# A change to a kernel

A Trainium2 kernel in Tile for eight cores. Each change is traced through the code before it is run; then its result is given, and at the end why.

## The inputs

From the reference program:

~~~python
D_MODEL = 1024
BATCH = 1
SEQ = 512
DEPTH = 2
N_MIXERS = 2
HEAD_DIM = 64
N_HEADS = D_MODEL // HEAD_DIM
FOX_HEADS = N_HEADS
DSA_Q_HEADS = N_HEADS
DSA_KV_HEADS = 4
GROUP = DSA_Q_HEADS // DSA_KV_HEADS
IDX_HEADS = 8
IDX_DIM = 64
TOPK_MAX = 256
Q_BLOCK = 128
D_FF = 2816
CONV_WIDTH = 3
EPS = 1e-6
FORGET_BIAS = 3.0
N_FOX_LAYERS = (DEPTH + 1) // 2
N_DSA_LAYERS = DEPTH // 2
FOX_IN = 3 * FOX_HEADS * HEAD_DIM + FOX_HEADS
DSA_QW = DSA_Q_HEADS * HEAD_DIM
DSA_KVW = DSA_KV_HEADS * HEAD_DIM
DSA_SPLITS = [DSA_QW, DSA_QW + DSA_KVW, DSA_QW + 2 * DSA_KVW,
              DSA_QW + 2 * DSA_KVW + IDX_HEADS * IDX_DIM,
              DSA_QW + 2 * DSA_KVW + IDX_HEADS * IDX_DIM + IDX_DIM]
DSA_IN = DSA_SPLITS[-1] + IDX_HEADS
kernel_name = 'hybrid_fox_dsa_convffn'
_drawn_inputs = setup_float32
def setup_float32(seed: int = 0) -> dict:
    key = jax.random.key(0)
    ks = jax.random.split(key, 24)
    f32 = jnp.float32
    def dense(k, shape, fan_in, mult=1.0):
        return jax.random.normal(k, shape, f32) * (mult * fan_in ** -0.5)
    def gain(k, shape):
        return 1.0 + 0.02 * jax.random.normal(k, shape, f32)
    return {
        'x': jax.random.normal(ks[0], (BATCH, SEQ, D_MODEL), f32),
        'c': jax.random.normal(ks[1], (BATCH, D_MODEL), f32),
        'w_ada': dense(ks[2], (DEPTH, D_MODEL, 6 * D_MODEL), D_MODEL, 0.5),
        'b_ada': 0.01 * jax.random.normal(ks[3], (DEPTH, 6 * D_MODEL), f32),
        'g_norm_mix': gain(ks[4], (DEPTH, D_MODEL)),
        'g_norm_ffn': gain(ks[5], (DEPTH, D_MODEL)),
        'fox_w_in': dense(ks[6], (N_FOX_LAYERS, D_MODEL, FOX_IN), D_MODEL),
        'fox_b_f': FORGET_BIAS + 0.1 * jax.random.normal(ks[7], (N_FOX_LAYERS, FOX_HEADS), f32),
        'fox_g_q': gain(ks[8], (N_FOX_LAYERS, HEAD_DIM)),
        'fox_g_k': gain(ks[9], (N_FOX_LAYERS, HEAD_DIM)),
        'fox_w_out': dense(ks[10], (N_FOX_LAYERS, FOX_HEADS * HEAD_DIM, D_MODEL), FOX_HEADS * HEAD_DIM),
        'dsa_w_in': dense(ks[11], (N_DSA_LAYERS, D_MODEL, DSA_IN), D_MODEL),
        'dsa_g_q': gain(ks[12], (N_DSA_LAYERS, HEAD_DIM)),
        'dsa_g_k': gain(ks[13], (N_DSA_LAYERS, HEAD_DIM)),
        'dsa_g_kidx': gain(ks[14], (N_DSA_LAYERS, IDX_DIM)),
        'dsa_w_out': dense(ks[15], (N_DSA_LAYERS, DSA_QW, D_MODEL), DSA_QW),
        'ffn_w_up': dense(ks[16], (DEPTH, D_MODEL, 2 * D_FF), D_MODEL),
        'ffn_conv_w': dense(ks[17], (DEPTH, CONV_WIDTH, D_FF), CONV_WIDTH),
        'ffn_conv_b': 0.01 * jax.random.normal(ks[18], (DEPTH, D_FF), f32),
        'ffn_w_down': dense(ks[19], (DEPTH, D_FF, D_MODEL), D_FF),
    }
def setup_float32(seed=0):
    import zlib
    import numpy as np
    out = dict(_drawn_inputs(seed))
    spreads = {}
    factors = {'g_norm_ffn': 3.821,
     'fox_b_f': 28.328,
     'fox_g_q': 7.79,
     'fox_g_k': 6.145,
     'dsa_g_q': 33.493,
     'dsa_g_k': 31.774,
     'dsa_g_kidx': 10.534,
     'ffn_conv_b': 5.371}
    for name, (base, spread) in spreads.items():
        noise = np.random.default_rng([zlib.crc32(name.encode()), seed]).standard_normal(out[name].shape)
        drawn = base * np.exp(spread * noise) if base else spread * noise
        out[name] = __import__('jax').numpy.asarray(drawn.astype(out[name].dtype))
    for name, factor in factors.items():
        out[name] = (out[name] * factor).astype(out[name].dtype)
    return out
def setup_inputs():
    return {k: jnp.asarray(v).astype(jnp.bfloat16) for k, v in setup_float32(0).items()}
~~~

## The kernel

This version passes the check below. Parts that the changes do not touch are left out, as marked.

~~~python
import numpy as np
import ml_dtypes
import concourse.bass as bass
from concourse import mybir
from concourse.kernels.custom_comms.mesh import tile_mesh_allgather_device, tile_mesh_alltoall_device
G = [list(range(8))]
ALL8 = ("core_a", "core_b", "hbm")
BF = mybir.dt.bfloat16
FH = mybir.dt.float16
F32 = mybir.dt.float32
ACT = mybir.ActivationFunctionType
ALU = mybir.AluOpType
AX = mybir.AxisListType
# ... lines 14 to 31 left out
def _constants():
# ... lines 33 to 37 left out
    triu = (r[:, None] <= r[None, :]).astype(np.float32)
    causal = np.where(r[None, :] > r[:, None], NEG, 0.0)
    idst = ((r[:, None] % 64) == (r[None, :] % 64)).astype(np.float32)
    k = np.arange(512)
    khi, klo = (k // 2 * 2).astype(np.float32), (k % 2).astype(np.float32)
    krow = np.zeros((128, 512), np.float32)
# ... lines 44 to 46 left out
    arow = np.zeros((128, 8 * 128), np.float32)
# ... lines 48 to 68 left out
def kernel(tc, ins, outs):
    nc = tc.nc
    out = outs[0]
    V, S, T, PE = nc.vector, nc.scalar, nc.gpsimd, nc.tensor
# ... lines 73 to 78 left out
    FM = ((0, 128), (128, 128), (256, 96))
    from contextlib import ExitStack
    with ExitStack() as es:
        es.enter_context(tc.manual_schedule(engines={mybir.EngineType.PE, mybir.EngineType.Activation, mybir.EngineType.DVE, mybir.EngineType.SP}))
        cp = es.enter_context(tc.sbuf_pool(name="cst", bufs=1))
        wk = es.enter_context(tc.sbuf_pool(name="wk", bufs=2))
        pa = es.enter_context(tc.psum_pool(name="pa", bufs=6))
        pb = es.enter_context(tc.psum_pool(name="pb", bufs=2))
        def T1(shape, dt, name, tag=None, bufs=None):
            if tag is None:
                return cp.tile(shape, dt, name=name)
            return cp.tile(shape, dt, name=name, tag=tag, bufs=bufs or 1)
        def EX(name, shape=(128, 8, 256), dt=FH):
            return T1(list(shape), dt, name, "ex", 4)
        def gather(out_, in_, stream, pattern="R p f -> S p R f"):
            tile_mesh_allgather_device(tc, out_, in_, pattern, replica_groups=G, stream=stream)
        def PA():
            return pa.tile([128, 512], F32, name="pa", tag="pa")
        def PB(dt=FH):
            return pb.tile([128, 1024], dt, name="pb", tag="pb")
        cc0 = T1([128, 1], BF, "cc0")
        S.dma_start(out=cc0[:], in_=ins["c"][:, :].rearrange("o p -> p o"))
        vr = T1([128, 128], BF, "vr")
        S.dma_start(out=vr[0:96, :], in_=ins["b_ada"][:, :].rearrange("l (g p) -> (l g) p", p=128))
        S.dma_start(out=vr[96:112, :], in_=ins["g_norm_mix"][:, :].rearrange("l (g p) -> (l g) p", p=128))
        S.dma_start(out=vr[112:128, :], in_=ins["g_norm_ffn"][:, :].rearrange("l (g p) -> (l g) p", p=128))
# ... lines 105 to 117 left out
        wfox = T1([128, 8, 386], BF, "wfox", "w6")
# ... lines 119 to 127 left out
        gr = T1([5, 2, 64], BF, "gr")
        for n, k in enumerate(["fox_g_q", "fox_g_k", "dsa_g_q", "dsa_g_k", "dsa_g_kidx"]):
            nc.sync.dma_start(out=gr[n:n + 1, :, :], in_=ins[k][0:1, :].unsqueeze(1).to_broadcast([1, 2, 64]))
        cvr = T1([8, 352], BF, "cvr")
        nc.sync.dma_start(out=cvr[0:6, :], in_=ins["ffn_conv_w"][:, :, :].rearrange("l t f -> (l t) f"))
        nc.sync.dma_start(out=cvr[6:8, :], in_=ins["ffn_conv_b"][:, :])
        xo = T1([128, 4, 128], BF, "xo")
        wfo = T1([128, 8, 128], BF, "wfo", "wo")
        wff = [T1([128, 8 * 704 + 3072], BF, "wff0")]
        wup, wdn = [], []
        wds = T1([128, 8, 2120], BF, "wds")
        ka = T1([128, 1536], BF, "ka")
        cmt = T1([128, 256], F32, "cmt")
        onef = T1([8, 128], F32, "onef")
        V.memset(onef[:], 1.0)
        epsc = T1([128, 2], F32, "epsc")
        V.memset(epsc[:, 0:1], 1e-6)
# ... lines 145 to 151 stand in the diff
        def gate(t):
            V.memset(t, 0.0)
        def tables(name):
            S.preload_act_table_set(name)
        def load_rest_ada():
            gate(wada[0:1, 0, 2048:2049])
            for n in range(2):
                nc.sync.dma_start(out=wada[:, 0, 2048 + 2048 * n:4096 + 2048 * n], in_=ins["w_ada"][0, :, 2048 + 2048 * n:4096 + 2048 * n])
# ... lines 160 to 163 left out
        def load_ffn(l):
            wup.append(wff[l][:, 0:5632].rearrange("p (c n) -> p c n", c=8))
            wdn.append(wff[l][:, 5632:8704].rearrange("p (j n) -> p j n", j=3))
            gate(wup[l][0:1, 0, 0:1])
            src = ins["ffn_w_up"][l].rearrange("(c p) n -> p c n", p=128)
            nc.sync.dma_start(out=wup[l][:, :, 0:352], in_=src[:, :, bass.ds(spid * 352, 352)])
            nc.sync.dma_start(out=wup[l][:, :, 352:704], in_=src[:, :, bass.ds(spid * 352 + 2816, 352)])
            nc.sync.dma_start(out=wdn[l][:, 0:2, :], in_=ins["ffn_w_down"][l, 0:256, :].rearrange("(j p) n -> p j n", p=128))
            nc.sync.dma_start(out=wdn[l][0:96, 2, :], in_=ins["ffn_w_down"][l, 256:352, :])
        dsrc = ins["dsa_w_in"][0].rearrange("(c p) n -> p c n", p=128)
        def load_dsa1():
            gate(wds[0:1, 0, 1024:1025])
            for n in range(2):
                nc.sync.dma_start(out=wds[:, 4 * n:4 * n + 4, 1024:2120], in_=dsrc[:, 4 * n:4 * n + 4, 1024:2120])
            for b in range(2):
                nc.sync.dma_start(out=cmt[64 * b:64 * b + 64, :], in_=d_cm[bass.ds(spid * 64, 64), b * 256:(b + 1) * 256])
        selw = []
        def load_dsa2():
            gate(wds[0:1, 0, 0:1])
            selw.extend([T1([128, 128], F32, "sela", "f32a"), T1([128, 128], F32, "selb", "f32b")])
            for n in range(2):
                nc.sync.dma_start(out=wds[:, 4 * n:4 * n + 4, 0:1024], in_=dsrc[:, 4 * n:4 * n + 4, 0:1024])
# ... lines 186 to 188 left out
        wdo = T1([128, 8, 128], BF, "wdo", "wo")
        osrc = ins["dsa_w_out"][0].rearrange("(j b i d) n -> b d j i n", j=2, b=2, i=4, d=64)
        def load_late():
            wff.append(T1([128, 8 * 704 + 3072], BF, "wff1", "w24"))
# ... lines 193 to 197 left out
        idh, oneh, blkh, stk = fh[:, 0:128], fh[:, 128:256], fh[:, 256:384], fh[:, 384:448]
        idb, oneb, triu, caus, idst = (bf[:, n * 128:(n + 1) * 128] for n in range(5))
        krow, arow = ka[:, 0:512], ka[:, 512:1536]
        def mm(o, l, r, start=True, stop=True):
            return PE.matmul(o, lhsT=l, rhs=r, start=start, stop=stop)
        cs = T1([128, 1], F32, "cs")
        S.activation(out=cs[:], in_=cc0[:], func=ACT.Silu)
# ... lines 205 to 207 left out
        V.tensor_tensor(out=cc[:, 1:2], in0=cs[:], in1=cc[:, 0:1], op=ALU.subtract)
        mod = T1([128, 96], F32, "mod")
# ... lines 210 to 250 left out
        V.scalar_tensor_tensor(out=a0[:], in0=mod[:, 8:16], scalar=1.0, in1=vec[:, 96:104], op0=ALU.add, op1=ALU.mult)
# ... lines 252 to 255 left out
        hT = T1([128, 8, 512], FH, "hT", "hh")
        qn = T1([128, 512], FH, "qn", "qn")
        kn = T1([128, 512], FH, "kn", "kn")
        vf = T1([128, 4, 128], FH, "vf")
        fl = T1([128, 4, 2], F32, "fl")
        pvv = [PA(), PA()]
        def fox_proj(c):
            for t in range(4):
                mm(pvv[t // 2][:, (t % 2) * 256:(t % 2) * 256 + 130], hT[:, c, t * 128:(t + 1) * 128], wfox[:, c, 256:386], c == 0 and t % 2 == 0, c == 7 and t % 2 == 1)
        for c in range(8):
            pt = PA()
            for t in range(4):
                mm(pt[:, t * 128:t * 128 + 128], xn[t][:, c * 128:(c + 1) * 128], dg0[:, t, :])
            if c % 2 == 0:
                S.activation(out=hT[:, c, :], in_=pt[:], func=ACT.Identity, scale=a0[:, c:c + 1], bias=mod[:, c:c + 1])
            else:
                V.tensor_scalar(out=hT[:, c, :], in0=pt[:], scalar1=a0[:, c:c + 1], scalar2=mod[:, c:c + 1], op0=ALU.mult, op1=ALU.add)
            if c >= 3:
# ... lines 274 to 312 stand in the diff
        lf = T1([128, 4, 2], F32, "lf")
        le = T1([128, 4, 2], F32, "le")
        V.scalar_tensor_tensor(out=le[:], in0=fl[:], scalar=-1.0, in1=fl[:], op0=ALU.mult, op1=ALU.max)
# ... lines 316 to 353 stand in the diff
                sm = wk.tile([128, 1], F32, name="sm", tag="sm", bufs=6)
                S.activation(out=p[:, 0:n], in_=ps[:, 0:n], func=ACT.Exp, bias=nm[:], accum_out=sm[:])
                st[i].update(p=p, sm=sm, n=n)
            def b(i):
                n = st[i]["n"]
                pt = PB()
                for kb in range(n // 128):
                    PE.transpose(pt[:, kb * 128:kb * 128 + 128], st[i]["p"][:, kb * 128:kb * 128 + 128], idh)
                pT = wk.tile([128, 512], FH, name="pT", tag="pT", bufs=3)
                if i % 2 == 0:
                    V.tensor_copy(pT[:, 0:n], pt[:, 0:n])
                else:
                    S.copy(out=pT[:, 0:n], in_=pt[:, 0:n])
                rc = wk.tile([128, 1], F32, name="rc", tag="rc", bufs=4)
                V.reciprocal(out=rc[:], in_=st[i]["sm"][:])
                st[i].update(pT=pT, rc=rc)
            po, ob = [None], [None]
            def c(i):
                hf = i % 2
                if hf == 0:
                    po[0] = PA()
                    ob[0] = wk.tile([128, 128], FH, name="ob", tag="ob", bufs=2)
                nk = st[i]["n"] // 128
                for kb in range(nk):
                    mm(po[0][:, 64 * hf:64 * hf + 64], st[i]["pT"][:, kb * 128:kb * 128 + 128], vtile(items[i], kb), kb == 0, kb == nk - 1)
                V.tensor_scalar(out=ob[0][:, 64 * hf:64 * hf + 64], in0=po[0][:, 64 * hf:64 * hf + 64], scalar1=st[i]["rc"][:], scalar2=None, op0=ALU.mult)
                st[i]["ob"] = ob[0]
            def d(i):
# ... lines 382 to 401 stand in the diff
            t, h = it
# ... lines 403 to 410 stand in the diff
            if t % 2 == 1:
                gather(og[t // 2][:], oT[:, (t - 1) * 128:(t + 1) * 128], "AB"[t // 2])
        own = T1([128, 2, 6], F32, "own")
        gown = T1([128, 4], F32, "gown")
        aown = T1([128, 4], F32, "aown")
        shf = T1([128, 2, 8], FH, "shf")
        cup = T1([128, 2, 6], F32, "cup")
        xT = T1([128, 512], F32, "xT0", "xT", 3)
        def own_mods(l):
            V.tensor_copy(own[:, l, :], mod[:, l * 48:l * 48 + 48].rearrange("p (g r) -> p g r", r=8)[:, :, bass.ds(vpid, 1)].rearrange("p g r -> p (g r)"))
            V.scalar_tensor_tensor(out=aown[:, l:l + 1], in0=own[:, l, 1:2], scalar=1.0, in1=gown[:, l:l + 1], op0=ALU.add, op1=ALU.mult)
            V.scalar_tensor_tensor(out=aown[:, 2 + l:3 + l], in0=own[:, l, 4:5], scalar=1.0, in1=gown[:, 2 + l:3 + l], op0=ALU.add, op1=ALU.mult)
            V.tensor_copy(shf[:, l, :], mod[:, l * 48 + 24:l * 48 + 32])
        def shift_up(l):
            ps = PA()
            for n in range(6):
                o, w = FM[n % 3]
                o += 352 * (n // 3)
                for c in range(8):
                    mm(ps[0:w, n:n + 1], wup[l][:, c, o:o + w], shf[:, l, c:c + 1], c == 0, c == 7)
            V.tensor_copy(cup[:, l, 0:2], ps[:, 0:2])
            V.tensor_copy(cup[0:96, l, 2:3], ps[0:96, 2:3])
            V.tensor_copy(cup[:, l, 3:5], ps[:, 3:5])
            V.tensor_copy(cup[0:96, l, 5:6], ps[0:96, 5:6])
        late = {}
# ... lines 436 to 441 stand in the diff
            V.tensor_copy(xT[:], pt[:, 0:512])
            V.tensor_copy(gown[:], vec[:, 96:128].rearrange("p (g r) -> p g r", r=8)[:, :, bass.ds(vpid, 1)].rearrange("p g r -> p (g r)"))
# ... lines 444 to 452 stand in the diff
        def norm_send(xt, a_col, hf, name):
            u = wk.tile([128, 256], FH, name="u", tag="u", bufs=2)
            V.tensor_scalar(out=u[:], in0=xt[:, HF[hf]], scalar1=a_col, scalar2=None, op0=ALU.mult)
            sq = wk.tile([128, 256], BF, name="sqb", tag="sqb", bufs=2)
# ... lines 457 to 477 stand in the diff
                self.asb = []
                for j in range(3):
                    asb = T1([128, 514], FH, f"asb{l}{j}", f"asb{j}")
                    V.memset(asb[:, 0:2], 0.0)
                    self.asb.append(asb)
                self.at = T1([128, 3, 512], FH, f"at{l}", "at")
# ... lines 484 to 491 stand in the diff
                o += 352 * g
                ps = PA()
# ... lines 494 to 516 stand in the diff
                sl = wk.tile([128, 256], FH, name="sl", tag="sl", bufs=3)
                S.activation(out=sl[0:w, :], in_=acc[0:w, :], func=ACT.Silu, bias=cvt[0:w, j, 6 + l:7 + l])
# ... lines 519 to 532 stand in the diff
                        for j, (o, w) in enumerate(FM):
                            mm(ps[:, 256 * u:256 * u + 256], wdn[self.l][0:w, j, s_ * 128:(s_ + 1) * 128], self.at[0:w, j, HF[hf]], j == 0, j == 2)
                    dst = self.yp[hf][:, 2 * s2:2 * s2 + 2, :].rearrange("p a b -> p (a b)")
                    if s2 % 2 == 0:
                        S.copy(out=dst, in_=ps[:])
                    else:
                        V.tensor_copy(dst, ps[:])
                self.yr[hf] = EX(f"yr{self.l}{hf}")
                tile_mesh_alltoall_device(tc, self.yr[hf][:], self.yp[hf][:], replica_groups=G, stream="AB"[hf])
            def total(self, hf, xt, xnew):
                ps = PA()
                for r in range(8):
                    mm(ps[:, 0:256], idh, self.yr[hf][:, r, :], r == 0, r == 7)
                resid(ps[:, 0:256], xt, xnew, own[:, self.l, 5:6], hf)
# ... lines 547 to 592 stand in the diff
                mm(ps[:, 0:256], wki[:, c, :], h[:, c, HF[hf]], c == 0, c == 7)
            return ps
        def keys(hf):
            ps = PA()
            for j in range(2):
                for c in range(8):
                    mm(ps[:, j * 256:j * 256 + 256], wds[:, c, 1024 + j * 128:1024 + (j + 1) * 128], h[:, c, HF[hf]], c == 0, c == 7)
            return ps
        def values(hf):
            ps = PA()
            for u in range(2):
# ... lines 604 to 621 stand in the diff
        ho = [hod[:, c, 0, :] for c in range(8)]
        pki = index_keys(1)
        normheads(pki[:, 0:256], kin[:, 256:512], gains[:, 4:5], 256)
        qiT = T1([128, 4, 64], FH, "qiT")
        ps = PA()
        for m in range(4):
            for c in range(8):
                mm(ps[:, m * 64:m * 64 + 64], wds[:, c, 1536 + m * 128:1536 + (m + 1) * 128], ho[c], c == 0, c == 7)
        S.copy(out=qiT[:].rearrange("p m q -> p (m q)"), in_=ps[:, 0:256])
        ps = PA()
        for c in range(8):
            mm(ps[:, 0:8], hod[:, c, :, :].rearrange("p b q -> p (b q)"), wds[:, c, 2112:2120], c == 0, c == 7)
# ... lines 634 to 638 left out
        wsel = T1([128, 4, 64], FH, "wsel")
        for m in range(4):
            V.tensor_scalar(out=wsel[:, m, :], in0=stk, scalar1=w2[:, m:m + 1], scalar2=None, op0=ALU.mult)
        rel = T1([128, 4, 512], FH, "rel", "w6")
        for m in range(4):
            ps = PA()
            for b in range(2):
                sl_ = slice(64 * b, 64 * b + 64)
                mm(ps[sl_, :], qiT[sl_, m, :], kin[sl_, :])
            if m % 2 == 0:
                S.activation(out=rel[:, m, :], in_=ps[:], func=ACT.Relu)
            else:
                V.tensor_scalar(out=rel[:, m, :], in0=ps[:], scalar1=0.0, scalar2=None, op0=ALU.max)
        psc = PA()
# ... lines 653 to 658 stand in the diff
        V.tensor_tensor(out=sc0[:], in0=psc[:, 0:256], in1=cmt[:], op=ALU.add)
        scw = T1([128, 256], F32, "scw")
        top = T1([128, 128], F32, "top")
        qn1 = T1([128, 8, 64], FH, "qn1", "qn")
        def rounds(lo, hi):
            for r in range(lo, hi):
                cur = sc0 if r == 0 else scw
                V.max(out=top[:, r * 8:(r + 1) * 8], in_=cur[:])
# ... lines 667 to 675 stand in the diff
                t = j * 4 + i
                for c in range(8):
# ... lines 678 to 687 stand in the diff
        ab = T1([128, 128], F32, "ab")
        V.tensor_copy(ab[:], ps[:, 0:128])
        mx = T1([128, 128], F32, "mx")
        V.tensor_tensor(out=mx[:], in0=ps[:, 128:256][:, ::-1], in1=ab[:], op=ALU.max)
        th = T1([128, 1], F32, "th")
        V.tensor_reduce(out=th[:], in_=mx[:], op=ALU.min, axis=AX.X)
        V.tensor_scalar(out=th[:], in0=th[:], scalar1=-1e29, scalar2=None, op0=ALU.max)
# ... lines 695 to 716 stand in the diff
            for t in range(4):
                mm(ps[:], wdo[:, 4 * j + t, :], ogv[:, :, t, :], j + t == 0, j * t == 3)
        x3 = T1([128, 512], F32, "x3", "xT", 3)
# ... lines 720 to 735 stand in the diff
            V.tensor_copy(xb[:, HF[hf]], x4[:, HF[hf]])
            pt = PB(BF)
            for t in range(2):
                PE.transpose(pt[:, t * 128:(t + 1) * 128], xb[:, 256 * hf + t * 128:256 * hf + (t + 1) * 128], idb)
            xq = wk.tile([128, 2, 128], BF, name="xq", tag="xq")
            V.tensor_copy(xq[:].rearrange("p t f -> p (t f)"), pt[:, 0:256])
            fin = EX(f"fin{hf}", (128, 2, 8, 128), BF)
            gather(fin[:], xq[:], "AB"[hf], "R p t f -> S p t R f")
            nc.sync.dma_start(out=out[0, 256 * hf:256 * hf + 256, :].rearrange("(t p) f -> p t f", p=128), in_=fin[:].rearrange("p t r f -> p t (r f)"))
        f1.total(0, x3, x4)
        f1.down(1)
        output(0)
        f1.total(1, x3, x4)
        output(1)
~~~

## The check

Each version is built for the chip and then run in the instruction-level simulator with its race detector on. The run must end, and the outputs must be finite and agree with the reference within bounds. A version can fail by a data race, a semaphore race, a deadlock, NaN or inf, wrong values, a read of memory that it has not written, or a refusal by the build. The simulator fills memory that was never written with NaN and refuses most reads of bytes that still belong to an earlier tile. Tile gives a tile its slot at its first write; tiles of one tag take their slots in the order in which the code first writes them, while other ready work may be reordered; a deadlock over slots is found when the kernel is built.

## Change 1, to the kernel above

~~~diff
--- before.py
+++ after.py
@@ -145,7 +145,9 @@
         V.memset(epsc[:, 1:2], 1.0)
         warm = T1([128, 512], BF, "warm", "asb0")
         V.memset(warm[:], 0.0)
-        cpt = T1([128, 4, 64], BF, "cpt")
+        sixteen = T1([64, 128], FH, "sixteen")
+        V.memset(sixteen[:], 16.0)
+        cpt = T1([128, 4, 64], FH, "cpt")
         V.memset(cpt[:], 0.0)
         mb = T1([128, 512], BF, "mb")
         T.memset(mb[:], 0.0)
@@ -274,39 +276,6 @@
                 fox_proj(c - 3)
         for c in range(5, 8):
             fox_proj(c)
-        pq, pk_ = PA(), PA()
-        for n, p in enumerate((pq, pk_)):
-            for c in range(8):
-                mm(p[:], wfox[:, c, n * 128:(n + 1) * 128], hT[:, c, :], c == 0, c == 7)
-        triuf = T1([128, 128], F32, "triuf", "f32a")
-        V.tensor_copy(triuf[:], triu)
-        onesf = T1([128, 128], F32, "onesf", "f32b")
-        V.tensor_copy(onesf[:], oneb)
-        pg = PB(BF)
-        PE.transpose(pg[:, 0:5], gr[:].rearrange("p a b -> p (a b)"), idb[0:5, 0:5])
-        for n, (o, w) in enumerate(FM):
-            PE.transpose(pg[0:w, 8 + n * 8:16 + n * 8], cvr[:, o:o + w], idb[0:8, 0:8])
-        gains = T1([128, 5], F32, "gains")
-        V.tensor_copy(gains[:], pg[:, 0:5])
-        V.tensor_scalar(out=gains[:, 0:1], in0=gains[:, 0:1], scalar1=0.125, scalar2=None, op0=ALU.mult)
-        V.tensor_scalar(out=gains[:, 2:3], in0=gains[:, 2:3], scalar1=0.125, scalar2=None, op0=ALU.mult)
-        cvt = T1([128, 3, 8], F32, "cvt")
-        for n, (o, w) in enumerate(FM):
-            V.tensor_copy(cvt[0:w, n, :], pg[0:w, 8 + n * 8:16 + n * 8])
-        def normheads(ps, o, g, n=512):
-            sq = wk.tile([128, 512], FH, name="sq", tag="sq")
-            S.activation(out=sq[:, 0:n], in_=ps, func=ACT.Square, scale=0.25)
-            p2 = PA()
-            mm(p2[:, 0:n], blkh, sq[:, 0:n])
-            rs = wk.tile([128, 512], F32, name="rs", tag="rs")
-            S.activation(out=rs[:, 0:n], in_=p2[:, 0:n], func=ACT.Ln, scale=0.25, bias=epsc[:, 0:1])
-            S.activation(out=rs[:, 0:n], in_=rs[:, 0:n], func=ACT.Exp, scale=-0.5)
-            if len(o.shape) == 3:
-                ps = ps.rearrange("p (a b) -> p a b", a=o.shape[1])
-                rv = rs[:, 0:n].rearrange("p (a b) -> p a b", a=o.shape[1])
-            else:
-                rv = rs[:, 0:n]
-            V.scalar_tensor_tensor(out=o, in0=ps, scalar=g, in1=rv, op0=ALU.mult, op1=ALU.mult)
         pv2 = [pvv[t2][:].rearrange("p (u n) -> p u n", u=2) for t2 in range(2)]
         for t2 in range(2):
             V.tensor_tensor(out=fl[:, 2 * t2:2 * t2 + 2, :], in0=pv2[t2][:, :, 128:130], in1=bfv[:].unsqueeze(1).to_broadcast([128, 2, 2]), op=ALU.add)
@@ -316,38 +285,75 @@
         S.activation(out=le[:], in_=le[:], func=ACT.Exp, scale=-1.0)
         S.activation(out=le[:], in_=le[:], func=ACT.Ln, bias=epsc[:, 1:2])
         V.scalar_tensor_tensor(out=lf[:], in0=fl[:], scalar=0.0, in1=le[:], op0=ALU.min, op1=ALU.subtract)
+        lfp = T1([128, 4, 2, 2], FH, "lfp")
+        V.tensor_scalar(out=lfp[:, :, 0, :], in0=lf[:], scalar1=-0.0625, scalar2=None, op0=ALU.mult)
+        V.scalar_tensor_tensor(out=lfp[:, :, 1, :], in0=lf[:], scalar=-0.0625, in1=lfp[:, :, 0, :], op0=ALU.mult, op1=ALU.subtract)
         for t2 in range(2):
             S.copy(out=vf[:, 2 * t2:2 * t2 + 2, :], in_=pv2[t2][:, :, 0:128])
+        gains = T1([128, 5], F32, "gains")
+        cvt = T1([128, 3, 8], F32, "cvt")
+        def norm_square(ps, n=512):
+            sq = wk.tile([128, 512], FH, name="sq", tag="sq")
+            S.activation(out=sq[:, 0:n], in_=ps, func=ACT.Square, scale=0.25)
+            return sq
+        def norm_sum(sq, n=512):
+            p2 = PA()
+            mm(p2[:, 0:n], blkh, sq[:, 0:n])
+            return p2
+        def norm_scale(ps, p2, o, g, n=512, eng=None):
+            rs = wk.tile([128, 512], F32, name="rs", tag="rs")
+            S.activation(out=rs[:, 0:n], in_=p2[:, 0:n], func=ACT.Ln, scale=0.25, bias=epsc[:, 0:1])
+            S.activation(out=rs[:, 0:n], in_=rs[:, 0:n], func=ACT.Exp, scale=-0.5)
+            if len(o.shape) == 3:
+                ps = ps.rearrange("p (a b) -> p a b", a=o.shape[1])
+                rv = rs[:, 0:n].rearrange("p (a b) -> p a b", a=o.shape[1])
+            else:
+                rv = rs[:, 0:n]
+            (eng or V).scalar_tensor_tensor(out=o, in0=ps, scalar=g, in1=rv, op0=ALU.mult, op1=ALU.mult)
+        def normheads(ps, o, g, n=512, eng=None):
+            norm_scale(ps, norm_sum(norm_square(ps, n), n), o, g, n, eng)
+        pq, pk_ = PA(), PA()
+        for c in range(8):
+            mm(pq[:], wfox[:, c, 0:128], hT[:, c, :], c == 0, c == 7)
+        sqq = norm_square(pq[:])
         pcum = PA()
         for t in range(4):
             for t2 in range(t + 1):
-                mm(pcum[:, t * 2:t * 2 + 2], triuf[:] if t2 == t else onesf[:], lf[:, t2, :], t2 == 0, t2 == t)
+                mm(pcum[:, t * 4:t * 4 + 4], triu if t2 == t else oneb, lfp[:, t2, :, :].rearrange("p a b -> p (a b)"), t2 == 0, t2 == t)
+        for c in range(4):
+            mm(pk_[:], wfox[:, c, 128:256], hT[:, c, :], c == 0, False)
+        p2q = norm_sum(sqq)
+        for c in range(4, 8):
+            mm(pk_[:], wfox[:, c, 128:256], hT[:, c, :], False, c == 7)
         ncum = T1([128, 4, 2], F32, "ncum")
-        V.tensor_scalar(out=ncum[:].rearrange("p t h -> p (t h)"), in0=pcum[:, 0:8], scalar1=-1.0, scalar2=None, op0=ALU.mult)
-        def split3(src, dst):
-            r = src
-            for n in range(3):
-                V.tensor_copy(dst(n), r[:])
-                if n < 2:
-                    r2 = wk.tile([128, 4, 2], F32, name="spl", tag="spl")
-                    V.tensor_tensor(out=r2[:], in0=r[:], in1=dst(n), op=ALU.subtract)
-                    r = r2
+        V.tensor_reduce(out=ncum[:], in_=pcum[:, 0:16].rearrange("p (t a b) -> p t b a", t=4, a=2), op=ALU.add, axis=AX.X)
         cv = cpt[:].rearrange("p t (h n) -> p t h n", h=2)
-        split3(ncum, lambda n: cv[:, :, :, n])
-        normheads(pq[:], qn[:], gains[:, 0:1])
-        normheads(pk_[:], kn[:], gains[:, 1:2])
-        pk = PB(BF)
+        V.tensor_copy(cv[:, :, :, 0], ncum[:])
+        V.tensor_tensor(out=cv[:, :, :, 1], in0=ncum[:], in1=cv[:, :, :, 0], op=ALU.subtract)
+        pk = PB()
         for t in range(4):
-            PE.transpose(pk[0:64, t * 128:(t + 1) * 128], cpt[:, t, :], idb)
-        augk = T1([64, 512], BF, "augk")
+            PE.transpose(pk[0:64, t * 128:(t + 1) * 128], cpt[:, t, :], idh)
+        augk = T1([64, 512], FH, "augk")
+        pg = PB(BF)
+        PE.transpose(pg[:, 0:5], gr[:].rearrange("p a b -> p (a b)"), idb[0:5, 0:5])
+        for n, (o, w) in enumerate(FM):
+            PE.transpose(pg[0:w, 8 + n * 8:16 + n * 8], cvr[:, o:o + w], idb[0:8, 0:8])
+        sqk = norm_square(pk_[:])
+        V.tensor_copy(gains[:], pg[:, 0:5])
+        V.tensor_scalar(out=gains[:, 0:1], in0=gains[:, 0:1], scalar1=0.125, scalar2=None, op0=ALU.mult)
+        norm_scale(pq[:], p2q, qn[:], gains[:, 0:1])
+        norm_scale(pk_[:], norm_sum(sqk), kn[:], gains[:, 1:2])
         V.tensor_copy(augk[:], pk[0:64, 0:512])
-        def attention(items, scores, width, vtile, finish, hooks):
+        def attention(items, scores, bias, width, vtile, finish, hooks):
             n_i = len(items)
             st = [dict() for _ in items]
+            def q(i):
+                st[i]["ps"] = PA()
+                scores(items[i], st[i]["ps"])
             def a(i):
-                ps = PA()
+                ps = st[i]["ps"]
                 n = width(items[i])
-                scores(items[i], ps)
+                bias(items[i], ps)
                 nm = wk.tile([128, 1], F32, name="nm", tag="nm", bufs=4)
                 V.tensor_reduce(out=nm[:], in_=ps[:, 0:n], op=ALU.max, axis=AX.X, negate=True)
                 p = wk.tile([128, 512], FH, name="pe", tag="pe", bufs=4)
@@ -382,20 +388,26 @@
                 pd = PB()
                 PE.transpose(pd[:, 0:128], st[i]["ob"][:], idh)
                 finish(items[i], pd[:, 0:128])
-            for i in range(min(3, n_i)):
-                a(i)
-            for i in range(n_i):
-                b(i)
-                if i + 3 < n_i:
-                    a(i + 3)
-                if i >= 1:
-                    c(i - 1)
-                if i >= 3 and i % 2 == 1:
-                    d(i - 2)
-                if i in hooks:
-                    hooks[i]()
-            c(n_i - 1)
-            d(n_i - 1)
+            def run():
+                for i in range(3):
+                    a(i)
+                for i in range(n_i):
+                    if i + 3 < n_i:
+                        q(i + 3)
+                    b(i)
+                    if i + 3 < n_i:
+                        a(i + 3)
+                    if i >= 1:
+                        c(i - 1)
+                    if i >= 3 and i % 2 == 1:
+                        d(i - 2)
+                    if i in hooks:
+                        hooks[i]()
+                c(n_i - 1)
+                d(n_i - 1)
+            for i in range(3):
+                q(i)
+            return run
         oT = T1([128, 512], FH, "oT", "oT")
         og = [EX("ogA"), EX("ogB")]
         def fox_scores(it, ps):
@@ -403,8 +415,11 @@
             n = (t + 1) * 128
             hs = slice(64 * h, 64 * h + 64)
             mm(ps[:, 0:n], qn[hs, t * 128:n], kn[hs, 0:n], True, False)
-            mm(ps[:, 0:n], oneb[32 * h:32 * h + 3, :], augk[32 * h:32 * h + 3, 0:n], False, False)
-            mm(ps[:, t * 128:n], idb, caus, False, True)
+        def fox_bias(it, ps):
+            t, h = it
+            n = (t + 1) * 128
+            mm(ps[:, t * 128:n], idb, caus, False, False)
+            mm(ps[:, 0:n], sixteen[32 * h:32 * h + 2, :], augk[32 * h:32 * h + 2, 0:n], False, True)
         def fox_finish(it, pd):
             t, h = it
             V.tensor_copy(oT[:, t * 128:(t + 1) * 128], pd)
@@ -436,6 +451,9 @@
         def hook_mvb():
             late["b"] = matvec_send(list(range(16, 48)), "b")
         def hook_x():
+            V.tensor_scalar(out=gains[:, 2:3], in0=gains[:, 2:3], scalar1=0.125, scalar2=None, op0=ALU.mult)
+            for n, (o, w) in enumerate(FM):
+                V.tensor_copy(cvt[0:w, n, :], pg[0:w, 8 + n * 8:16 + n * 8])
             pt = PB(BF)
             for t in range(4):
                 PE.transpose(pt[:, t * 128:(t + 1) * 128], xo[:, t, :], idb)
@@ -444,9 +462,9 @@
         def hook_own():
             matvec_take(late["b"])
             own_mods(0)
-        attention([(t, h) for t in range(4) for h in range(2)], fox_scores, lambda it: (it[0] + 1) * 128,
+        attention([(t, h) for t in range(4) for h in range(2)], fox_scores, fox_bias, lambda it: (it[0] + 1) * 128,
                   lambda it, kb: vf[:, kb, 64 * it[1]:64 * it[1] + 64], fox_finish,
-                  {0: hook_mvb, 2: hook_x, 4: hook_own, 6: lambda: shift_up(0)})
+                  {0: hook_mvb, 2: hook_x, 4: hook_own})()
         HF = (slice(0, 256), slice(256, 512))
         def resid(ps, xt, xnew, gt, hf):
             V.scalar_tensor_tensor(out=xnew[:, HF[hf]], in0=ps, scalar=gt, in1=xt[:, HF[hf]], op0=ALU.mult, op1=ALU.add)
@@ -457,21 +475,23 @@
             S.activation(out=sq[:], in_=xt[:, HF[hf]], func=ACT.Square)
             ug = EX(f"ug{name}{hf}")
             gather(ug[:], u[:], "AB"[hf])
-            ps = PA()
-            mm(ps[0:1, 0:256], oneb[:, 0:1], sq[:])
+            return dict(ug=ug, sq=sq, hf=hf)
+        def norm_stat(d):
+            ps = PA()
+            mm(ps[0:1, 0:256], oneb[:, 0:1], d["sq"][:])
             row = wk.tile([1, 256], F32, name="row", tag="row", bufs=2)
             V.tensor_copy(row[:], ps[0:1, 0:256])
-            rows = wk.tile([8, 256], F32, name="rows", tag="rows", bufs=2)
-            gather(rows[:], row[:], "s" + "AB"[hf], "R p f -> S (R p) f")
-            return ug, rows
-        def norm_take(rows, dt):
+            d["rows"] = wk.tile([8, 256], F32, name="rows", tag="rows", bufs=2)
+            gather(d["rows"][:], row[:], "s" + "AB"[d["hf"]], "R p f -> S (R p) f")
+        def norm_take(d, dt):
+            rows = d["rows"]
             ps = PA()
             mm(ps[:, 0:256], onef[:], rows[:])
             ln = wk.tile([128, 256], F32, name="ln", tag="ln", bufs=1)
             S.activation(out=ln[:], in_=ps[:, 0:256], func=ACT.Ln, scale=1.0 / 1024, bias=epsc[:, 0:1])
             rbc = wk.tile([128, 256], dt, name="rbc", tag="rbc" + ("h" if dt == FH else "f"), bufs=2)
             S.activation(out=rbc[:], in_=ln[:], func=ACT.Exp, scale=-0.5)
-            return rbc
+            d["rbc"] = rbc
         class Ffn:
             def __init__(self, l):
                 self.l = l
@@ -484,8 +504,8 @@
                 self.yp = [T1([128, 8, 256], FH, f"yp{l}{h}", f"yp{h}") for h in range(2)]
                 self.yr = [None, None]
                 self.st = [None, None]
-            def set(self, hf, ug, rbc):
-                self.st[hf] = (ug, rbc)
+            def set(self, hf, d):
+                self.st[hf] = (d["ug"], d["rbc"])
             def up(self, hf, j, g):
                 ug = self.st[hf][0]
                 o, w = FM[j]
@@ -494,23 +514,25 @@
                 for c in range(8):
                     mm(ps[0:w, 0:256], wup[self.l][:, c, o:o + w], ug[:, c, :], c == 0, c == 7)
                 return ps
-            def up_a(self, hf):
+            def up_a(self, hf, between=None):
                 l, rbc = self.l, self.st[hf][1]
                 self.sl = []
                 for j, (o, w) in enumerate(FM):
                     ps = self.up(hf, j, 0)
+                    if j == 0 and between:
+                        between()
                     asb = self.asb[j]
                     lo = 2 + 256 * hf
                     V.tensor_tensor(out=asb[0:w, lo:lo + 256], in0=ps[0:w, 0:256], in1=rbc[0:w, :], op=ALU.mult)
                     V.tensor_scalar(out=asb[0:w, lo:lo + 256], in0=asb[0:w, lo:lo + 256], scalar1=cup[0:w, l, j:j + 1], scalar2=None, op0=ALU.add)
+                    self.sl.append(self.conv(hf, j))
             def conv(self, hf, j):
                 l = self.l
                 o, w = FM[j]
-                asb = self.asb[j]
-                tap = lambda tp: (asb[0:w, tp + 256 * hf:tp + 256 * hf + 256], cvt[0:w, j, l * 3 + tp:l * 3 + tp + 1])
+                tap = lambda tp: (self.asb[j][0:w, tp + 256 * hf:tp + 256 * hf + 256], cvt[0:w, j, l * 3 + tp:l * 3 + tp + 1])
                 acc = wk.tile([128, 256], F32, name="acc", tag="acc", bufs=2)
                 v, k = tap(0)
-                V.tensor_scalar(out=acc[0:w, :], in0=v, scalar1=k, scalar2=None, op0=ALU.mult)
+                S.activation(out=acc[0:w, :], in_=v, func=ACT.Copy, scale=k)
                 for tp in (1, 2):
                     v, k = tap(tp)
                     V.scalar_tensor_tensor(out=acc[0:w, :], in0=v, scalar=k, in1=acc[0:w, :], op0=ALU.mult, op1=ALU.add)
@@ -519,14 +541,16 @@
                 return sl
             def up_g(self, hf):
                 l, rbc = self.l, self.st[hf][1]
+                sls = self.sl
                 for j, (o, w) in enumerate(FM):
-                    sl = self.conv(hf, j)
                     pgt = self.up(hf, j, 1)
                     gr_ = wk.tile([128, 256], F32, name="gr_", tag="gr_", bufs=2)
                     V.tensor_tensor(out=gr_[0:w, :], in0=pgt[0:w, 0:256], in1=rbc[0:w, :], op=ALU.mult)
-                    V.scalar_tensor_tensor(out=self.at[0:w, j, HF[hf]], in0=gr_[0:w, :], scalar=cup[0:w, l, 3 + j:4 + j], in1=sl[0:w, :], op0=ALU.add, op1=ALU.mult)
-            def down(self, hf):
+                    V.scalar_tensor_tensor(out=self.at[0:w, j, HF[hf]], in0=gr_[0:w, :], scalar=cup[0:w, l, 3 + j:4 + j], in1=sls[j][0:w, :], op0=ALU.add, op1=ALU.mult)
+            def down(self, hf, between=None):
                 for s2 in range(4):
+                    if s2 == 2 and between:
+                        between()
                     ps = PA()
                     for u in range(2):
                         s_ = 2 * s2 + u
@@ -547,46 +571,58 @@
         x1 = T1([128, 512], F32, "x1", "xT", 3)
         sent = [None, None]
         f0 = Ffn(0)
-        for hf in range(2):
+        def y_fox(hf):
             ps = PA()
             for c in range(8):
                 mm(ps[:, 0:256], wfo[:, c, :], og[hf][:, c, :], c == 0, c == 7)
             resid(ps[:, 0:256], xT, x1, own[:, 0, 2:3], hf)
             sent[hf] = norm_send(x1, aown[:, 2:3], hf, "f0")
-        rbc = norm_take(sent[0][1], F32)
-        f0.set(0, sent[0][0], rbc)
-        f0.up_a(0)
+        y_fox(0)
+        shift_up(0)
+        norm_stat(sent[0])
+        y_fox(1)
+        norm_take(sent[0], F32)
+        def ffn_body(f, first, second):
+            f.set(0, first)
+            def b():
+                norm_stat(second)
+                norm_take(second, F32)
+                f.set(1, second)
+                tables("silu_and_others")
+            f.up_a(0, b)
+            f.up_g(0)
+            f.up_a(1)
+            f.down(0)
+            f.up_g(1)
+        load_dsa1()
+        late["c"] = None
+        ffn_body(f0, *sent)
+        tables("natural_log_exp_and_others")
+        x2 = T1([128, 512], F32, "x2", "xT", 3)
         late["c"] = matvec_send(list(range(48, 96)), "c")
-        rbc = norm_take(sent[1][1], F32)
-        f0.set(1, sent[1][0], rbc)
-        load_dsa1()
-        tables("silu_and_others")
-        f0.up_g(0)
-        f0.up_a(1)
-        f0.down(0)
+        f0.total(0, x1, x2)
         matvec_take(late["c"])
         own_mods(1)
-        f0.up_g(1)
-        tables("natural_log_exp_and_others")
+        sent[0] = norm_send(x2, aown[:, 1:2], 0, "d")
+        f0.down(1, lambda: norm_stat(sent[0]))
         wki = T1([128, 8, 128], BF, "wki")
         for b in range(2):
             S.copy(out=wki[:, :, 64 * b:64 * b + 64], in_=wds[:, :, 2048:2112])
-        x2 = T1([128, 512], F32, "x2", "xT", 3)
-        f0.total(0, x1, x2)
-        sent[0] = norm_send(x2, aown[:, 1:2], 0, "d")
-        f0.down(1)
         h = T1([128, 8, 512], FH, "hd", "hh")
         kin = T1([128, 512], FH, "kin", "kn")
         kn1 = T1([128, 2, 512], FH, "kn1")
         v1 = T1([128, 4, 256], FH, "v1")
-        def make_h(hf, ug, rbc, cs_):
-            for c in cs_:
-                t_ = wk.tile([128, 256], FH, name="hx", tag="hx", bufs=3)
-                V.tensor_tensor(out=t_[:], in0=ug[:, c, :], in1=rbc[:], op=ALU.mult)
-                if c % 2 == 0:
-                    V.tensor_scalar(out=h[:, c, HF[hf]], in0=t_[:], scalar1=mod[:, 48 + c:49 + c], scalar2=None, op0=ALU.add)
-                else:
-                    S.activation(out=h[:, c, HF[hf]], in_=t_[:], func=ACT.Identity, bias=mod[:, 48 + c:49 + c])
+        def make_h(hf, d):
+            ug, rbc = d["ug"], d["rbc"]
+            for g in range(2):
+                t_ = wk.tile([128, 4, 256], FH, name="hx", tag="hx", bufs=2)
+                V.tensor_tensor(out=t_[:], in0=ug[:, 4 * g:4 * g + 4, :], in1=rbc[:].unsqueeze(1).to_broadcast([128, 4, 256]), op=ALU.mult)
+                for u in range(4):
+                    c = 4 * g + u
+                    if c % 2 == 0:
+                        V.tensor_scalar(out=h[:, c, HF[hf]], in0=t_[:, u, :], scalar1=mod[:, 48 + c:49 + c], scalar2=None, op0=ALU.add)
+                    else:
+                        S.activation(out=h[:, c, HF[hf]], in_=t_[:, u, :], func=ACT.Identity, bias=mod[:, 48 + c:49 + c])
         def index_keys(hf):
             ps = PA()
             for c in range(8):
@@ -604,18 +640,22 @@
                 t = 2 * hf + u
                 for c in range(8):
                     mm(ps[:, u * 256:u * 256 + 256], h[:, c, t * 128:(t + 1) * 128], wds[:, c, 1280:1536], c == 0, c == 7)
+            return ps
+        def values_out(hf, ps):
             S.copy(out=v1[:, 2 * hf:2 * hf + 2, :].rearrange("p a b -> p (a b)"), in_=ps[:])
-        rbc = norm_take(sent[0][1], FH)
-        make_h(0, sent[0][0], rbc, range(8))
+        norm_take(sent[0], FH)
+        make_h(0, sent[0])
         f0.total(1, x1, x2)
         sent[1] = norm_send(x2, aown[:, 1:2], 1, "d")
         pki = index_keys(0)
-        pkk = keys(0)
-        normheads(pki[:, 0:256], kin[:, 0:256], gains[:, 4:5], 256)
-        values(0)
-        normheads(pkk[:], kn1[:, :, 0:256], gains[:, 3:4])
-        rbc = norm_take(sent[1][1], FH)
-        make_h(1, sent[1][0], rbc, range(8))
+        norm_stat(sent[1])
+        sqi = norm_square(pki[:, 0:256], 256)
+        pkk0 = keys(0)
+        norm_scale(pki[:, 0:256], norm_sum(sqi, 256), kin[:, 0:256], gains[:, 4:5], 256)
+        norm_take(sent[1], FH)
+        pv0 = values(0)
+        values_out(0, pv0)
+        make_h(1, sent[1])
         hod = T1([128, 8, 2, 64], FH, "hod")
         for b in range(2):
             V.tensor_copy(hod[:, :, b, :], h[:, :, bass.ds(vpid * 64, 64)])
@@ -653,6 +693,7 @@
         for b in range(2):
             for m in range(4):
                 mm(psc[64 * b:64 * b + 64, 0:256], wsel[:, m, :], rel[:, m, b * 256:(b + 1) * 256], m == 0, m == 3)
+        normheads(pkk0[:], kn1[:, :, 0:256], gains[:, 3:4], eng=T)
         load_dsa2()
         load_late()
         sc0 = T1([128, 256], F32, "sc0")
@@ -667,9 +708,9 @@
                 if r < 15:
                     V.match_replace(out=scw[:], in_to_replace=top[:, r * 8:(r + 1) * 8], in_values=cur[:], imm_value=-3.0e38)
         pkk = keys(1)
-        values(1)
-        rounds(0, 9)
-        normheads(pkk[:], kn1[:, :, 256:512], gains[:, 3:4])
+        pv1 = values(1)
+        normheads(pkk[:], kn1[:, :, 256:512], gains[:, 3:4], eng=T)
+        values_out(1, pv1)
         ps = PA()
         for j in range(2):
             for i in range(4):
@@ -678,10 +719,25 @@
                     for b in range(2):
                         hd = (8 * j + 4 * b + i) * 64
                         mm(ps[64 * b:64 * b + 64, t * 64:t * 64 + 64], wds[:, c, hd:hd + 64], ho[c], c == 0, c == 7)
-        rounds(9, 16)
-        normheads(ps[:], qn1[:].rearrange("p t q -> p (t q)"), gains[:, 2:3])
-        f1 = Ffn(1)
-        shift_up(1)
+        normheads(ps[:], qn1[:].rearrange("p t q -> p (t q)"), gains[:, 2:3], eng=T)
+        rounds(0, 16)
+        oT1 = T1([128, 512], FH, "oT1", "oT")
+        og1 = [EX("og1A"), EX("og1B")]
+        def dsa_scores(it, ps):
+            j, pr, b = it
+            hs = slice(64 * b, 64 * b + 64)
+            t = (j * 2 + b) * 2 + pr
+            mm(ps[:], qn1[hs, j * 4 + 2 * pr:j * 4 + 2 * pr + 2, :].rearrange("p i q -> p (i q)"), kn1[hs, j, :], True, False)
+            mm(ps[:], arow[:, t * 128:(t + 1) * 128], krow, False, False)
+        def dsa_bias(it, ps):
+            mm(ps[:], idst, mb[:], False, True)
+        def dsa_finish(it, pd):
+            j, pr, b = it
+            V.tensor_copy(oT1[:, (2 * j + pr) * 128:(2 * j + pr + 1) * 128], pd)
+            if pr == 1:
+                gather(og1[j][:], oT1[:, j * 256:(j + 1) * 256], "AB"[j])
+        dsa_run = attention([(j, pr, b) for j in range(2) for pr in range(2) for b in range(2)], dsa_scores, dsa_bias, lambda it: 512,
+                            lambda it, kb: v1[:, kb, (2 * it[0] + it[2]) * 64:(2 * it[0] + it[2] + 1) * 64], dsa_finish, {})
         ps = PA()
         mm(ps[:, 0:128], selw[0][:], top[:])
         mm(ps[:, 128:256], selw[1][:], top[:])
@@ -695,22 +751,9 @@
         for b in range(2):
             hs = slice(64 * b, 64 * b + 64)
             V.tensor_scalar(out=mb[hs, b * 256:(b + 1) * 256], in0=sc0[hs, :], scalar1=th[hs, :], scalar2=NEG, op0=ALU.is_lt, op1=ALU.mult)
-        oT1 = T1([128, 512], FH, "oT1", "oT")
-        og1 = [EX("og1A"), EX("og1B")]
-        def dsa_scores(it, ps):
-            j, pr, b = it
-            hs = slice(64 * b, 64 * b + 64)
-            t = (j * 2 + b) * 2 + pr
-            mm(ps[:], qn1[hs, j * 4 + 2 * pr:j * 4 + 2 * pr + 2, :].rearrange("p i q -> p (i q)"), kn1[hs, j, :], True, False)
-            mm(ps[:], arow[:, t * 128:(t + 1) * 128], krow, False, False)
-            mm(ps[:], idst, mb[:], False, True)
-        def dsa_finish(it, pd):
-            j, pr, b = it
-            V.tensor_copy(oT1[:, (2 * j + pr) * 128:(2 * j + pr + 1) * 128], pd)
-            if pr == 1:
-                gather(og1[j][:], oT1[:, j * 256:(j + 1) * 256], "AB"[j])
-        attention([(j, pr, b) for j in range(2) for pr in range(2) for b in range(2)], dsa_scores, lambda it: 512,
-                  lambda it, kb: v1[:, kb, (2 * it[0] + it[2]) * 64:(2 * it[0] + it[2] + 1) * 64], dsa_finish, {})
+        dsa_run()
+        f1 = Ffn(1)
+        shift_up(1)
         ps = PA()
         for j in range(2):
             ogv = og1[j][:].rearrange("p r (t q) -> p r t q", q=64)
@@ -720,16 +763,9 @@
         for hf in range(2):
             resid(ps[:, HF[hf]], x2, x3, own[:, 1, 2:3], hf)
             sent[hf] = norm_send(x3, aown[:, 3:4], hf, "f1")
-        rbc = norm_take(sent[0][1], F32)
-        f1.set(0, sent[0][0], rbc)
-        f1.up_a(0)
-        rbc = norm_take(sent[1][1], F32)
-        f1.set(1, sent[1][0], rbc)
-        tables("silu_and_others")
-        f1.up_g(0)
-        f1.up_a(1)
-        f1.down(0)
-        f1.up_g(1)
+        norm_stat(sent[0])
+        norm_take(sent[0], F32)
+        ffn_body(f1, *sent)
         x4 = T1([128, 512], F32, "x4", "xT", 3)
         xb = T1([128, 512], BF, "xb")
         def output(hf):
~~~

### Trace

1. The diff, hunk by hunk.
 - Setup: `sixteen` [64,128] fp16 is added, and `cpt` becomes fp16.
 - Fox head: q/k projection moved; `triuf`/`onesf` and `split3` go; `lfp` (fp16 hi/lo pair) is new. `normheads` splits into `norm_square`, `norm_sum`, `norm_scale`, with an `eng` argument. `pg` (PB) is now read over a longer span.
 - `attention`: returns `run`; `q(i)` issues scores, `a(i)` adds the bias. The first three `q` run at the call.
 - Fox bias: `fox_bias` uses `sixteen` and two rows of `augk`. The hooks lose `shift_up(0)`; `hook_x` gains the `cvt` copies.
 - Norm/FFN: `norm_stat` is separated; `up_a` runs the convolution; tap 0 goes to ScalarE; `ffn_body` is added.
 - DSA: `make_h` works in groups of four; `values_out` is split off; `pkk0` is held past `psc`; three `normheads` calls pass `eng=T`; `dsa_run` starts after the threshold.

2. Forget-gate arithmetic. `lfp[:, :, 0, :]` holds -lf/16 in fp16 and `lfp[:, :, 1, :]` the remainder. `pcum` for t=0 takes columns 0:4 with one matmul (`triu`), for t=1 columns 4:8 with `oneb` then `triu`, for t=3 columns 12:16 with four. Each group finishes before the next starts, and the columns are disjoint. The later `first_mm` clears bits of a finished group, not its data. `ncum` reduces over a, giving [128,4,2]. The result is -cum/16, and the factor 16.0 in `sixteen` undoes the scaling. Old code added three parts with ones, so the sign and size match.

3. Are the rows of `augk` written? `cpt` is zeroed whole, `cv[:, :, :, 0]` and `[..., 1]` take hi and lo, and four transposes fill `pk[0:64, 0:512]`, an fp16 PB tile with an fp16 identity. `augk[:]` copies all of it. `fox_bias` reads rows 0:2 and 32:34, with `sixteen` at the same partitions, both covered by its memset. This closes.

4. Open accumulation between `q` and `a`. `fox_scores` issues `mm(ps[:, 0:n], qn..., kn..., True, False)`; later `fox_bias` adds without start. Each `ps` is a PA tile of 2 KiB, one bank, so a start in another tile clears nothing here. For t=3 the causal matmul writes columns 384:512, whose bits the score matmul set, so it adds; the bias matmul then covers 0:512. The interleaving of `pk_` with `p2q` is likewise in separate banks.

5. Could PA run out? In fox, `pvv` is last read by the `vf` copies, before `pq` is last used. At the three `q` calls the projections' readers have all been issued earlier. In `run`, at i=0, live tiles are ps0..ps2 (three), q(3) makes at most four, and `po` one more, with each ps freed by its `Exp`. `hook_mvb` calls `matvec_send`, whose body is left out, so its PSUM use is not counted. In DSA, `pkk0` occupies one slot from `keys(0)` to after `psc`, while `ps` for `rel`, `pki`, `pv0` pass through the other five. No cycle appears in the printed lines.

6. Could PB stall on `pg`? There are two PB slots, and `pg` is read last in `hook_x` at i=2. Before that, `b(0)`, `b(1)`, `b(2)` each take a PB. `pk` is freed by the `augk` copy, and slots come from a free pool, so the second slot serves each in turn: `b(0)` is freed by the VectorE copy, `b(1)` by the ScalarE copy. `d` first runs at i=3. In `hook_x` the `cvt` copies stand before `pt = PB(BF)`. Under the free-pool allocation this closes, apart from the omitted `matvec_send`.

7. Moved reads. `gains[:, 0:1]` is scaled before `norm_scale(pq...)`. `gains[:, 2:3]` is scaled in `hook_x`, ahead of its DSA use. `cvt[0:w, n, :]` is written there too, ahead of `conv`. `shift_up(0)` needs `shf` from `own_mods(0)` in `hook_own` at i=4, and now runs after `y_fox(0)`; `cup` is first read in `f0.up_a`. `own[:, 1, ...]` and `aown[:, 1:2]` come from `own_mods(1)` before the `"d"` send. `mod[:, 48+c]` is taken before `make_h`.

8. FFN order. `up_a(0, b)`: at j=0 the matmuls issue, then `between()` runs `norm_stat`, `norm_take` and the table load, then `asb`, then `conv`. Three `sl` tiles fill the three buffers. `up_g(0)` reads all three; `up_a(1)` then writes three more; `up_g(1)` reads those. `f.set(1, second)` writes `st[1]` while `up_a(0)` has already bound `rbc` from `st[0]`. The tap `S.activation(out=acc..., func=ACT.Copy, scale=k)` uses an SBUF [w,1] pointer scale, and ScalarE computes func(scale·in+bias). Nothing here fails.

9. The `eng=T` operands. `V, S, T, PE = nc.vector, nc.scalar, nc.gpsimd, nc.tensor`, so T is GpSimd. The call is `normheads(pkk0[:], kn1[:, :, 0:256], gains[:, 3:4], eng=T)`. Where does `pkk0` live? `keys` returns `ps = PA()`, and `PA` allocates from `tc.psum_pool(name="pa", bufs=6)`. Is it copied to SBUF on the way? In `norm_scale` the output has three dims, so `ps = ps.rearrange("p (a b) -> p a b", a=o.shape[1])`, only a view. Then `(eng or V).scalar_tensor_tensor(out=o, in0=ps, scalar=g, in1=rv, ...)` runs with `eng` = T. `in0` is therefore a PSUM operand of a GpSimd instruction. `in1` (`rs`), the scalar and the output are SBUF, but that does not rescue `in0`.

10. Does anything permit this? The Trainium skill, in "PSUM — Partial Sum Buffer", states that GpSimd has neither a read nor a write port to PSUM and that any GpSimd op with a PSUM operand fails the back end's verifier. "GPSIMD Engine Reference" likewise gives its PSUM access as none. The engine is chosen by name here, not through `nc.any`, so Tile has no choice to reroute. No data-dependent branch guards the call.

11. The other two calls repeat it. `normheads(pkk[:], kn1[:, :, 256:512], ..., eng=T)` reads the PA tile from `keys(1)`. `normheads(ps[:], qn1[:].rearrange(...), ..., eng=T)` reads the PA tile of the q projection. All three instructions are traced unconditionally.

12. Remaining places. The first three `dsa_scores` are issued at the `attention(...)` call, after `qn1` and `kn1` are written in program order; `mb` is written before `dsa_run()`. `rounds(0, 16)` completes `top` before the `selw` matmuls. `make_h` broadcasts `rbc` over four chunks with matching [128,4,256] shapes, and its two `hx` buffers suffice for two groups. No further fault is met.

13. Weighing. The arithmetic, the split accumulation groups and the moved reads close on the printed lines; slot use closes except for the hidden matvec body. The GpSimd read of PSUM is certain on every schedule and is met while the kernel is built, before any simulated instruction. The forecast is a refusal by the build, at the `eng=T` `scalar_tensor_tensor` with `in0` in PSUM.

Verdict before the run: the build refuses it (chance of passing: 3 in 100).

### Result

The version was refused by the build.

~~~text
ValueError: I-1410: Engine Pool is invalid for TensorScalarPtr instruction. Must be DVE. A scalar_tensor_tensor runs only on the Vector engine (DVE), and the compiler refuses the program. Use nc.vector.scalar_tensor_tensor
~~~

## Trying a fix

The message refuses a TensorScalarPtr instruction, the form of `scalar_tensor_tensor`, on engine Pool, and demands DVE. Steps 9 to 11 named the right calls, but rested on the PSUM operand; the build objects already to the opcode on that engine, wherever its operands lie. Change 1 added `(eng or V).scalar_tensor_tensor(...)`, and `T` is `nc.gpsimd`. The calls on `pkk0`, `pkk` and the query `ps` pass `eng=T`, so each would be refused. A repair that keeps the fused multiply has to issue it on VectorE. Splitting it into Pool instructions would not suffice, because `in0` is a `PA()` tile, which GpSimd cannot read without a further copy into SBUF. Dropping `eng=T` at all three calls selects `V` and keeps every moved call, the split helpers and the deferred run.

~~~diff
--- before.py
+++ after.py
@@ -694,5 +694,5 @@
             for m in range(4):
                 mm(psc[64 * b:64 * b + 64, 0:256], wsel[:, m, :], rel[:, m, b * 256:(b + 1) * 256], m == 0, m == 3)
-        normheads(pkk0[:], kn1[:, :, 0:256], gains[:, 3:4], eng=T)
+        normheads(pkk0[:], kn1[:, :, 0:256], gains[:, 3:4])
         load_dsa2()
         load_late()
@@ -710,5 +710,5 @@
         pkk = keys(1)
         pv1 = values(1)
-        normheads(pkk[:], kn1[:, :, 256:512], gains[:, 3:4], eng=T)
+        normheads(pkk[:], kn1[:, :, 256:512], gains[:, 3:4])
         values_out(1, pv1)
         ps = PA()
@@ -720,5 +720,5 @@
                         hd = (8 * j + 4 * b + i) * 64
                         mm(ps[64 * b:64 * b + 64, t * 64:t * 64 + 64], wds[:, c, hd:hd + 64], ho[c], c == 0, c == 7)
-        normheads(ps[:], qn1[:].rearrange("p t q -> p (t q)"), gains[:, 2:3], eng=T)
+        normheads(ps[:], qn1[:].rearrange("p t q -> p (t q)"), gains[:, 2:3])
         rounds(0, 16)
         oT1 = T1([128, 512], FH, "oT1", "oT")
~~~

All three multiplies then run on VectorE, which accepts the instruction and reads PSUM, as the unmarked calls already do. They stand before `rounds(0, 16)` and hold no new tiles. The refusal may have hidden other faults: `hx` grows from 1536 to 4096 bytes per partition, `ACT.Copy` now takes a pointer scale, and `pg` holds a PB slot past the left-out `matvec_send`. Printed slot counts stay within their pools, so a pass is more likely than not. Chance of passing: 74 in 100.

The patched version passed the check.

The pass confirms that with the three multiplies on VectorE the build accepts the program and the outputs agree; the patched version was not run on a chip. The patch cures the fault for the check. It gives up the part of the change that moved these multiplies to Pool. Mending `norm_scale` instead would have needed an SBUF copy of the PSUM input and a Pool instruction other than `scalar_tensor_tensor`. The pass tests the three hunks together, none alone.

## Why change 1 failed

The deciding rule comes from the message: `scalar_tensor_tensor` is an instruction of the Vector engine alone. Before the change `norm_scale`'s work stood in `normheads` and called `V.scalar_tensor_tensor` by name, so no caller could choose another engine.

On a chip. The build refuses this version, so no program exists and nothing reaches a chip.

The trace in hindsight. The forecast was right, but by a wrong cause. Step 9 reached the guilty instruction, then condemned its operand: "`in0` is therefore a PSUM operand of a GpSimd instruction". That is true, yet the build stopped on the opcode. Step 13 is false in placing the refusal at "The GpSimd read of PSUM". The PSUM fault is absent from the patched version too, where VectorE reads `ps`, so the pass does not tell the two faults apart; the message does.

Steps 5 and 6 rested on the left-out body of `matvec_send`. The patched version keeps the attention code, the hooks and the order of the calls, so its pass settles those slot doubts in build and simulator.

To carry over. When a change sends an existing helper to another engine through an argument, check both that the exact instruction is allowed on that engine and that the engine can reach the memories of its operands; here `scalar_tensor_tensor` was Vector-only and its input was also in PSUM.
